# A change to a kernel

A Trainium2 kernel in raw Bass. Each change is traced through the code before it is run; then its result is given, and at the end why.

## The inputs

From the reference program:

~~~python
D_MODEL = 1024
BATCH = 1
SEQ = 1024
DEPTH = 2
N_MIXERS = 3
POOL_WINDOWS = (2, 4, 8, 16)
POOL_GROUPS = len(POOL_WINDOWS)
POOL_GROUP_DIM = D_MODEL // POOL_GROUPS
SGU_CHUNK = 128
SGU_WIDTH = D_MODEL
SGU_HEAD_DIM = 128
SGU_HEADS = SGU_WIDTH // SGU_HEAD_DIM
MLA_HEADS = 16
MLA_Q_LORA = 256
MLA_KV_LORA = 128
MLA_NOPE = 128
MLA_ROPE = 64
MLA_V = 128
ROPE_THETA = 10000.0
Q_BLOCK = 128
D_FF = 4 * D_MODEL
RMS_EPS = 1e-6
LN_EPS = 1e-5
MAX_POS_OFFSET = 4096
N_POOL_LAYERS = len(range(0, DEPTH, N_MIXERS))
N_SGU_LAYERS = len(range(1, DEPTH, N_MIXERS))
N_MLA_LAYERS = len(range(2, DEPTH, N_MIXERS))
DEPTH_2 = 1
GRID_W = 64
HEAD_DIM = 64
D_MIX = D_MODEL
A_HEADS = 8
A_KV_HEADS = 2
B_HEADS = 8
A_WIDTH = A_HEADS * HEAD_DIM
A_KV_WIDTH = A_KV_HEADS * HEAD_DIM
B_WIDTH = B_HEADS * HEAD_DIM
SPLITS = (A_WIDTH, A_KV_WIDTH, A_KV_WIDTH, A_WIDTH, B_WIDTH, B_WIDTH, B_WIDTH, B_WIDTH)
D_IN = sum(SPLITS)
AXIS_DIM = HEAD_DIM // 2
ROPE_PAIRS = AXIS_DIM // 2
def setup_inputs(seed=0):
    out = dict(first_inputs(seed))
    for name, value in second_inputs(seed + 1).items():
        if name != "x":
            out[name + "_2"] = value
    return out
def setup_inputs(seed=0):
    import zlib
    import numpy as np
    out = dict(_drawn_inputs(seed))
    spreads = {}
    factors = {'sgu_ln_g': 4.222,
     'sgu_ln_b': 8.0,
     'sgu_b_s': 2.808,
     'norm_gain_2': 8.0,
     'q_norm_a_2': 8.0,
     'k_norm_a_2': 8.0,
     'na_rpb_2': 35.89,
     'final_norm_gain_2': 7.776}
    for name, (base, spread) in spreads.items():
        noise = np.random.default_rng([zlib.crc32(name.encode()), seed]).standard_normal(out[name].shape)
        drawn = base * np.exp(spread * noise) if base else spread * noise
        out[name] = __import__('jax').numpy.asarray(drawn.astype(out[name].dtype))
    for name, factor in factors.items():
        out[name] = (out[name] * factor).astype(out[name].dtype)
    return out
~~~

## The kernel

This version passes the check below. Parts that the changes do not touch are left out, as marked.

~~~python
import concourse.bass as bass
import numpy as np
from concourse import mybir
F32 = mybir.dt.float32
F32R = mybir.dt.float32r
ALU = mybir.AluOpType
ACT = mybir.ActivationFunctionType
AX_X = mybir.AxisListType.X
P = 128
S = 1024
D = 1024
KT = D // P
NH = 2
H = S // NH
F = 4 * D
UC = 256
UNIT = KT * UC
CHUNKS = F // UC
# ... lines 19 to 23 left out
HD = 64
QT = S // P
GRID = 64
ROWS = S // GRID
NKH, NKW = 8, 16
SLOTS = 8
PAIR = 2 * QT
LAST_SLOT = 0
# ... lines 32 to 44 left out
PRODUCTS = (("S1", "T1", "D", True), ("A11", "B11", "A", True), ("S2", "T2", "B", True), ("S3", "T3", "C", True),
# ... lines 46 to 48 left out
RAW = 8
# ... lines 50 to 60 left out
def neighbourhood(qt):
    first = [min(max(r - NKH // 2, 0), ROWS - NKH) for r in (2 * qt, 2 * qt + 1)]
# ... lines 63 to 72 left out
class Tally:
# ... lines 74 to 87 left out
    def loads(self, n, first=0, ahead=0):
        v = (self.n["v"] // PAIR + 1 + ahead - first) * n
        return self.reg * (self.per["v"] // PAIR * n) + v if self.reg is not None else v
# ... lines 91 to 179 left out
def reach(eng, sem, count):
    if not isinstance(count, int) or count > 0:
        eng.wait_ge(sem, count)
def build(nc, x_in, cols_in, const_in, c_in, ada_w, ada_t, pool_w, sgu_in, sgu_ws, sgu_bs, sgu_out, w1, w2,
          rope_in, mask_in, w_in2, rpb, w_out2, out):
    top = [(nc.sbuf_base + 31) // 32 * 32]
    def sb(name, shape, dt=F32, at=None):
        size = 4 * int(np.prod(shape[1:]))
        where = top[0] if at is None else at
        if at is None:
            top[0] += (size + 31) // 32 * 32
        assert where + size <= nc.sbuf_usable_end, name
        return nc.alloc_sbuf_tensor_at(name, shape, dt, offset=where)
# ... lines 193 to 203 left out
    both = sb("both", [P, 4])
# ... lines 205 to 217 left out
    t_at = top[0]
# ... lines 219 to 223 left out
    acc_at = top[0] = t_at + 16 * S
# ... lines 225 to 229 left out
    m_slot = {"22": sb("slot22", [P, 2, H], at=x_at + 16 * S), "11": sb("slot11", [P, 2, H], at=x_at + 20 * S),
              "21": sb("slot21", [P, 2, H], at=x_at + 28 * S), "12": sb("slot12", [P, 2, H], at=acc_at + 4 * S)}
    m_full = {"22": sb("full22", [P, H], at=x_at + 12 * S), "11": sb("full11", [P, H], at=x_at + 24 * S),
              "21": sb("full21", [P, H], at=acc_at), "12": sb("full12", [P, H], at=acc_at + 2 * S)}
    U1 = sb("U1", [P, H], at=x_at + 14 * S)
    U2 = sb("U2", [P, H], at=x_at + 26 * S)
    first_buf = (sb("first0", [P, 4, H], at=acc_at), sb("first1", [P, 4, H], at=x_at))
    UT = sb("UT", [P, OUTS, H], at=acc_at)
    S_sum = sb("S_sum", [P, H], at=acc_at + 8 * S)
    Vhi = sb("Vhi", [P, 2, KT, P], F32R, at=t_at)
    Vlo = sb("Vlo", [P, 2, KT, P], F32R, at=t_at + 4 * 2 * S)
    ws = sb("ws", [P, KT, P], at=acc_at)
# ... lines 242 to 245 left out
    bstat = sb("bstat", [P, KT, 2, 6], at=t_at)
# ... lines 247 to 249 left out
    PW = sb("PW", [P, UNIT], at=m_at + 32 * S)
# ... lines 251 to 258 left out
    w_at = m_at + 32 * S
    rows = sb("rows", [1, 2, D], at=w_at + 4 * UNIT)
    row2 = sb("row2", [1, 1, D], at=w_at + 12 * UNIT + 4 * D)
    window = sb("window", [P, 4])
    shift = sb("shift", [P, KT])
    QX = nc.dram_tensor("q_heads", (2, 16, HD, S), F32).ap()
    KX = nc.dram_tensor("k_heads", (2, 12, HD, S), F32).ap()
    VX = nc.dram_tensor("v_heads", (12, S, 2, HD), F32).ap()
    NF, NI = 14 * GRID, 9 * GRID
    BX = nc.dram_tensor("position_bias", (8, P, NF + NI), F32).ap()
# ... lines 269 to 271 left out
    squared = [sb(f"TB{i}", [P, H], at=t_at + at * S) for i, at in enumerate((4, 6, 10, 12))]
    rope = sb("rope", [P, 2, S], at=acc_at)
    QN = sb("QN", [P, 2, H], at=x_at + 8 * S)
    RT = sb("RT", [P, 2, H], at=x_at + 12 * S)
    COS = sb("COS", [P, 2, H], at=t_at)
    RF = sb("RF", [P, 2, H], at=x_at + 16 * S)
    HR = sb("HR", [P, 2, 8])
    HX = sb("HX", [P, 4, P], at=t_at + 8 * S)
# ... lines 280 to 283 left out
    KL = sb("KL", [P, 2, S], F32R, at=m_at + 16 * S)
    VT = sb("VT", [P, 2, QT, P], F32R, at=m_at + 24 * S)
    spare = 1 - LAST_SLOT
    bias = (sb("bias0", [P, NF + NI], at=w_at + 4 * UNIT * spare), sb("bias1", [P, NF + NI], at=w_at + 4 * UNIT * (2 + spare)))
# ... lines 288 to 302 stand in the diff
    hidden = nc.dram_tensor("hidden", (CHUNKS, len(SIDES), P, H), F32).ap()
    PS_ALL = nc.alloc_psum_tensor("banks", [P, 8, H], F32)
    A, Dn, B6, B7 = PS_ALL[:, 0:2, :], PS_ALL[:, 2:6, :], PS_ALL[:, 6, :], PS_ALL[:, 7, :]
    SB_, TP, OB = PS_ALL[:, 0:4, :], PS_ALL[:, 4:6, :], PS_ALL[:, 6:8, :]
# ... lines 307 to 309 left out
    def con(name):
        a, b = CONST[name]
        return const[:, a:b]
# ... lines 313 to 318 left out
    def up_bank(i):
        return A[:, i % A_BANKS, :]
    def first_bank(i):
        return PS_ALL[:, (0, 1, 3, 4, 5, 6, 7, 2)[i], :]
    def fast_bank(name, g):
        return PS_ALL[:, {"A": 1, "B": 3, "C": 4, "D": (0, 5)[g % 2]}[name], :]
# ... lines 325 to 335 left out
        slot, at = (base, q) if q < 4 else (1 - base, q - 4)
# ... lines 337 to 351 left out
        s, at = (T.n["u"] + 2 + n % RAW // 4) % STAGES, n % 4 * H
# ... lines 353 to 382 left out
        at = 3 * KT + KH2 + k
# ... lines 384 to 469 left out
    qk_loaded, v_loaded, bias_loaded, raw_loaded = raw_in[0:2], raw_in[2:4], raw_in[4:6], 16 * 2 * 7 * CHUNKS // RAW
    bias_masked, mask_loaded = sem("bias_masked"), raw_in[6]
# ... lines 472 to 474 left out
    pad_zeroed, window_zeroed = sem("pad_zeroed"), sem("window_zeroed")
    t_ready, th_done, tl_done = sem("t_ready"), sem("th_done"), sem("tl_done")
    o_ready, ot_done, os_done, mixed_done = sem("o_ready"), sem("ot_done"), sem("os_done"), sem("mixed_done")
# ... lines 478 to 501 left out
        return ada_t[l].rearrange("(a p) k -> p a k", p=P)[:, cc * KT + 2 * q:cc * KT + 2 * q + 2, :]
    src_pool = pool_w.rearrange("g (k p) n -> p (g k) n", p=P)
    def lagged(u, lag, kind, before):
        w = u - lag
# ... lines 506 to 511 stand in the diff
    def probs_t(x, u, kind, k, m):
        k += neighbourhood(u % QT)[0] // 2 if kind == "B" else 0
        return x[:, (u // 4) % 2, k:k + m, (u % 4) * P:(u % 4 + 1) * P]
    def key_tiles(kind, g):
        return range(KT) if kind == "A" else range(2 * (g % 2), 2 * (g % 2) + 6)
    def piece(n):
        return H if n % H == 0 else n // 2
    def width(kind, u):
        return S if kind == "A" else neighbourhood(u % QT)[1] * GRID
    def nothing(T, *_):
        pass
    def walk(eng, parts):
        do = {**dict.fromkeys(STEPS, nothing), **parts}
        T = Tally()
# ... lines 526 to 531 left out
        def split(src, kind=None):
# ... lines 533 to 560 left out
        T.add(q=KT)
        do["pool"](T)
        T.add(u=21, ada=8, mod=4, w=2, c=1, b=16, g=1, d=16)
# ... lines 564 to 634 left out
        T.add(sp=1)
# ... lines 636 to 638 left out
        T.add(sp=1)
# ... lines 640 to 658 left out
        T.add(c=4)
# ... lines 660 to 675 left out
        T.add(h=2 * KT)
# ... lines 677 to 679 left out
        T.add(sp=1)
# ... lines 681 to 683 left out
        T.add(sp=1)
        norm(4, "blocks")
        ahead = [src_in(w_in2, c) for c in range(1, 13)] + [src_in(w_out2, c) for c in range(4)]
        for T.lead in range(2):
            do["ahead"](T, ahead[T.lead])
        T.lead = 2
# ... lines 690 to 694 left out
        T.add(c=-1)
        do["v_a"](T)
        T.add(a=2, c=1)
        step("silu", nxt(3), dict(a=4), 0)
        stores("vals", 0, P, P)
        T.add(d=8, o=8, ol=8)
# ... lines 701 to 712 left out
        for kind in "AB":
# ... lines 714 to 728 left out
        T.add(x=2 * KT, d=16, h=2 * KT)
# ... lines 730 to 732 left out
    def load_head(eng, T, kind, i, e, what, ahead=0):
        head, kv = heads_of(kind, i, e)
        if what == "v":
            reach(eng, o_ready, T("vg", 2 * e - 2 + 4 * ahead))
            eng.dma_start(VT[:, e].bitcast(F32), VX[bass.ds(kv, 1)]
                          .rearrange("a (k p) s d -> p (a k) (s d)", p=P)).then_inc(v_loaded[e], 16)
            return
        if what == "bias":
            eng.wait_ge(mask_loaded, raw_loaded + 16)
# ... lines 742 to 754 left out
        for s in range(2):
            eng.dma_start(buffer[s * HD:(s + 1) * HD, e, :].bitcast(F32), src[s]).then_inc(qk_loaded[e], 16)
# ... lines 757 to 759 left out
    with block:
        @block.sync
        def _(sync):
# ... lines 763 to 774 left out
            def load_c(row):
                sync.dma_start(X[:, row, :], bass.AP(c_saved.tensor, 0, [[0, P], [1, D]])).then_inc(c_row_in, 16)
# ... lines 777 to 803 left out
            def first_tile(T, l, i):
# ... lines 805 to 808 left out
                sync.dma_start(hidden[i // 4, SIDES.index(side)], first_place(i)).then_inc(f_stored[i // 4][i % 4], 16)
# ... lines 810 to 814 left out
            def store_block(p, g, n):
                b = BLOCKS[n][0]
                sync.wait_ge(m_square, 4 * g + n + 1)
                sync.dma_start(hidden[p + 2, SIDES.index("B" + b)], m_slot[b][:, 0, :]).then_inc(b_stored[b], 16)
# ... lines 819 to 825 left out
            def side_stored(l, p, q):
                name = SIDES[q]
                if p < 2:
                    j = {"B11": 0, "T1": 0, "B21": 1, "T4": 1, "T3": 2, "B22": 3, "T2": 3}[name]
                    sync.wait_ge(f_stored[p][j], 16 * (l * (1 if name == "T3" else 2) + (1 if name[0] == "B" or name == "T3" else 2)))
# ... lines 831 to 1031 left out
        def _(pool):
# ... lines 1033 to 1044 left out
            def add_squares(T, order, i):
# ... lines 1046 to 1057 left out
                before = sq_tile(order, i - 1) if k == 1 else acc_sum
                nc.gpsimd.tensor_tensor(acc_sum, before, sq_tile(order, i), ALU.add).then_inc(sum_done, 1)
            def constant_term():
                pool.wait_ge(const_loaded, 16)
                pool.wait_ge(own_window, 4)
                nc.gpsimd.tensor_tensor(window[:], window[:], con("invc")[:, 15:64:16], ALU.mult).then_inc(own_window, 1)
# ... lines 1064 to 1143 left out
            def project(T, j, gate, first, then=None):
# ... lines 1145 to 1159 left out
                                        ALU.mult).then_inc(cos_done, 1)
            def spatial(T):
                pool.wait_ge(ws_loaded, 32)
                for h in range(KT):
                    nc.gpsimd.tensor_tensor(ws[:, h, :], ws[:, h, :], con("tri"), ALU.mult).then_inc(ws_masked, 1)
# ... lines 1165 to 1171 stand in the diff
                if part == 0:
                    pool.wait_ge(mask_loaded, raw_loaded + 16)
                    pool.wait_ge(bias_loaded[e], raw_loaded + T.loads(16, 4, ahead))
# ... lines 1175 to 1182 stand in the diff
                           ((2, 4, 256, 512), (7, 8, 0, 128), (2, 3, 128, 256)))[g]
                for x in (PTh, PTl):
                    for k0, k1, q0, q1 in outside:
                        nc.gpsimd.memset(x[:, g, k0:k1, q0:q1].bitcast(F32), 0.0).then_inc(window_zeroed, 1)
            def gated(T, g, tile):
                e = g // 2 % 2
                part, hf = slice(e * HD, (e + 1) * HD), g % 2
                reach(pool, mixed_done, T("vg", g))
                pool.wait_ge(os_done, T("vg", g + 1))
                dst = X[part, bass.ds(tile, 1), half(hf)].rearrange("p a n -> p (a n)")
# ... lines 1193 to 1211 stand in the diff
            def tile_of(kind, i, previous):
                return i + (4 if kind == "B" else 0) - (1 if previous else 0)
            def attend_end(T):
                pool.wait_ge(mixed_done, T("vg", -3))
                scale(T, -2, "B")
                pool.wait_ge(probs_scaled, T("v", -1))
                gated(T, -3, KT - 1)
                pool.wait_ge(mixed_done, T("vg", -2))
                scale(T, -1, "B")
# ... lines 1221 to 1227 left out
        def _(act):
# ... lines 1229 to 1231 left out
            def split(T, src):
# ... lines 1233 to 1238 left out
                nc.scalar.activation(Whi[:, T.n["w"] % 2, :], stage[:, s, :], ACT.Copy).then_inc(w_hi, 1)
# ... lines 1240 to 1256 left out
            def deviation(T, order, hf, dual=False):
# ... lines 1258 to 1260 left out
                if dual:
                    nc.scalar.activation(std1[:, hf, :], pair_of(hf, 0), ACT.Sqrt, scale=1.0 / D,
                                         bias=epsc[:, 0:1]).then_inc(std1_ready, 1)
                    act.wait_ge(both_ready, hf + 1)
                source = both[:] if dual else stats(hf, order)[:, 0:4]
                nc.scalar.activation(std[:], source, ACT.Sqrt, scale=1.0 / D,
                                     bias=epsc[:, 2:3] if dual else epsc[:, 0:1]).then_inc(std_ready, 1)
            def norm_hi(T, which, n):
# ... lines 1269 to 1271 left out
                nc.scalar.activation(Hhi[:, k, half(hf)], normed_tile(which, n), ACT.Identity, bias=shift).then_inc(hi_done, 1)
# ... lines 1273 to 1275 left out
            def opening(T):
# ... lines 1277 to 1281 left out
                for hf in range(NH):
                    act.wait_ge(x_sum, hf + 1)
                    nc.scalar.activation(std1[:, hf, :], stats(hf)[:, 0:4], ACT.Sqrt, scale=1.0 / D,
                                         bias=epsc[:, 0:1]).then_inc(x_std, 1)
# ... lines 1286 to 1290 left out
            def copy_row(cc):
                act.wait_ge(row_ready, cc + 1)
                act.wait_ge(unit_done, 4 * cc + 4)
                for h in range(2):
                    nc.scalar.activation((rows[0:1, cc, half(h)] if cc < 2 else row2[0:1, 0, half(h)]),
                                         row_bank(cc, h), ACT.Copy).then_inc(row_copied, 1)
            def scaled(n):
                k = pooled_tile(n)
                act.wait_ge(po_ready, n + 1)
                nc.scalar.activation(PG[:, k, :], PO[:, k, :], ACT.Identity, scale=gain[:, 0, k:k + 1],
                                     bias=shift[:, k:k + 1]).then_inc(pooled_g, 1)
            def pool(T):
# ... lines 1303 to 1314 left out
                for h in range(2):
                    at = slice(h * UNIT // 2, (h + 1) * UNIT // 2)
                    nc.scalar.activation(Whi[:, 1, at], stage[:, 20 % STAGES, at], ACT.Copy).then_inc(w_hi, 1)
# ... lines 1318 to 1332 left out
            def pass_hi(T, l, t, base, q):
# ... lines 1334 to 1336 left out
                if PRODUCTS[q][0] in ("S1", "S3", "S2", "S4"):
                    act.wait_ge(ps_sums, 4 * n + ("S1", "S3", "S2", "S4").index(PRODUCTS[q][0]) + 1)
                nc.scalar.activation(pass_columns(t, operand_at(base, q, t)[0]), pass_source(T, t, q), ACT.Copy).then_inc(ps_hi, 1)
            def right_hi(T, l, p, q):
                n = len(SIDES) * p + q
                act.wait_ge(raw_in[n % RAW], 16 * (len(SIDES) * CHUNKS // RAW * l + n // RAW + 1))
                nc.scalar.activation(right_side(SIDES[q], p % KH2)[0], raw_tile(T, n), ACT.Copy).then_inc(raw_hi, 1)
            def passes(T, gate, l, t, base, then):
                o = PASSES[t][0]
                steps = right_steps(t)
                for q in order_of(t):
                    act.wait_ge(pass_done, done_by(l, t, q))
                    if q == 1 and t == FIRST_PASS[o]:
                        if t == 2:
                            act.wait_ge(t_stored["T3"], 16 * PAIRS * (l + 1))
                        nc.scalar.activation(UT[:, o, :], fast_bank("A", t), ACT.Copy).then_inc(u_begun, 1)
# ... lines 1353 to 1359 left out
                    if t == NPASS - 1 and q == 3:
                        s = T.n["u"] % STAGES
                        act.wait_ge(stage_in[s], T.fill() * 16)
                        nc.scalar.activation(Whi[:, T.n["w"] % 2, :], stage[:, s, :], ACT.Copy).then_inc(w_hi, 1)
# ... lines 1364 to 1381 left out
            def combine(T, l, name):
                for k in range(KH2 if name in SUMS else 0):
# ... lines 1384 to 1389 left out
                    nc.scalar.activation(right_side(name, k)[0], sum_place(name, k), ACT.Identity,
                                         bias=sum_shift(l, name, k)).then_inc(sums_hi, 1)
# ... lines 1392 to 1398 left out
            def operand_hi(T, g, base, q):
# ... lines 1400 to 1402 left out
                if PRODUCTS[q][0] in ("S1", "S3", "S2", "S4"):
                    act.wait_ge(w_sums, 4 * g + ("S1", "S3", "S2", "S4").index(PRODUCTS[q][0]) + 1)
                nc.scalar.activation(columns_of(operand_at(base, q)[0]), operand_source(s, q), ACT.Copy).then_inc(op_hi, 1)
# ... lines 1406 to 1425 left out
            def fast(T, l, p, base, unit, last):
# ... lines 1427 to 1440 left out
                nc.scalar.activation(U1[:], fast_bank("A", g), ACT.Copy).then_inc(first_copied, 1)
# ... lines 1442 to 1460 left out
            def gates(T, j):
                if j == 3:
                    act.wait_ge(unit_done, T("u", -1))
                for hf in range(NH):
                    for f in range(FT):
# ... lines 1466 to 1470 left out
                        nc.scalar.activation(X[:, j * FT + f, half(hf)], A[:, i % 2, :], ACT.Gelu).then_inc(a_free, 1)
            def normalise_v(T):
                act.wait_ge(v_norm, 1)
                nc.scalar.activation(vstd[:], mv[:, :, 1], ACT.Sqrt, scale=1.0, bias=epsc[:, 1:2]).then_inc(v_std, 1)
# ... lines 1475 to 1477 left out
            def upper_half(T, j):
# ... lines 1479 to 1482 left out
                for h in range(2):
                    nc.scalar.activation(WShi[:, h, :], ws[:, 2 * j + h, :], ACT.Copy).then_inc(hi_done, 1)
                    nc.scalar.activation(Vhi[:, h], V[:, :, (2 * j + h) * P:(2 * j + h + 1) * P],
                                         ACT.Copy).then_inc(hi_done, 1)
            def resplit(T):
                act.wait_ge(a_ready, T("a"))
                for hf in range(NH):
                    for k in range(KT):
                        act.wait_ge(d_free, T("d", 4 * (k // 2) + 2 * (k % 2) + hf + 1 - 2 * KT))
                        nc.scalar.activation(Hhi[:, k, half(hf)], X[:, k, half(hf)], ACT.Copy).then_inc(hi_done, 1)
            def upper(hf, ks):
                for k in ks:
                    nc.scalar.activation(Hhi[:, k, half(hf)], X[:, k, half(hf)], ACT.Copy).then_inc(hi_done, 1)
            def split_x(T, hf):
                if hf == 0:
                    act.wait_ge(mixed_done, T("vg", -1))
                    upper(0, LAST_SPLIT[7:])
                else:
                    upper(1, LAST_SPLIT[:7])
                    act.wait_ge(mixed_done, T("vg"))
                    upper(1, LAST_SPLIT[7:])
            def last_unit(T, c):
                act.wait_ge(max_done, T("v"))
                act.wait_ge(o_ready, T("vg"))
                act.wait_ge(stage_in[T.n["u"] % STAGES], T.fill() * 16)
                nc.scalar.activation(last_weights(c)[0], stage[:, T.n["u"] % STAGES, :], ACT.Copy).then_inc(w_hi, 1)
# ... lines 1509 to 1521 left out
            def heads(T, what, j, nf):
                for i in range(2 * nf):
# ... lines 1524 to 1532 left out
                    nc.scalar.activation(copies[r % len(copies)][:], head_bank(r), ACT.Copy).then_inc(head_copied, 1)
# ... lines 1534 to 1539 left out
            def head_std(r):
                if r >= 0:
                    act.wait_ge(ss_ready, r + 1)
                    reach(act, hx_own, r - 1)
                    nc.scalar.activation(HR[:, r % 2, :], Dn[:, 0, 0:8], ACT.Sqrt, scale=1.0 / HD,
                                         bias=epsc[:, 0:1]).then_inc(sd_done, 1)
            def head_hi(T, r, i):
                if r >= 0:
                    act.wait_ge(rf_done, r + 1)
                    nc.scalar.activation(OH[:, slot_for(T, i, 2 if r < 8 else 8), :], RF[:, r % 2, :], ACT.Copy).then_inc(out_hi, 1)
            def plain(T, what, head):
                for i in range(4):
                    slot = slot_for(T, i)
                    act.wait_ge(d_ready, T("d", i + 1))
                    nc.scalar.activation(OH[:, slot, :], Dn[:, i, :], ACT.Copy,
                                         scale=HD ** -0.5 if what == "q" else 1.0).then_inc(out_hi, 1)
            def v_a(T):
                for hf in range(NH):
                    act.wait_ge(a_ready, T("a", hf + 1))
                    nc.scalar.activation(VF[:, hf, :], A[:, hf, :], ACT.Copy).then_inc(a_free, 1)
# ... lines 1560 to 1562 left out
            def vals(T, head, at, n, tokens=range(QT)):
                for i in tokens:
                    slot = slot_for(T, i)
                    act.wait_ge(d_ready, T("d", i + 1))
                    nc.scalar.activation(OH[:, slot, 0:n], Dn[:, i % 4, 0:n], ACT.Copy).then_inc(out_hi, 1)
            def silu(T, j):
                for i in range(4):
                    hf, f = i // 2, i % 2
                    act.wait_ge(a_ready, T("a", i + 1))
                    if j > 0:
                        act.wait_ge(out_lo, T.n["r"])
                    nc.scalar.activation(X[:, j * FT + f, half(hf)], A[:, i % 2, :], ACT.Silu).then_inc(a_free, 1)
                    if j == 0 and i == 0:
# ... lines 1576 to 1588 stand in the diff
                for g, first, m in banks(width(kind, u)):
                    act.wait_ge(t_ready, T("v2", 2 * u + g + 1))
                    if u % 4 == 0:
                        reach(act, o_ready, T("vg", u // 4 - 1))
                    nc.scalar.activation(probs_t(PTh, u, kind, first, m), TP[:, g, 0:m * P]
                                         .rearrange("p (k q) -> p k q", q=P), ACT.Copy).then_inc(th_done, 1)
# ... lines 1595 to 1613 stand in the diff
                probs_hi(T, -1, "B")
                lower_half(T, -2)
                upper(0, LAST_SPLIT[2:5])
                act.wait_ge(o_ready, T("vg"))
                upper(0, LAST_SPLIT[5:7])
                lower_half(T, -1)
# ... lines 1620 to 1625 left out
        def _(dve):
# ... lines 1627 to 1633 left out
            def ada(T, l, cc, q):
# ... lines 1635 to 1641 left out
                for h in range(2):
                    part, at = stage[:, s, h * D:(h + 1) * D], 2 * q + h
                    ins = nc.vector.tensor_tensor_reduce(out=part, in0=part, in1=c_row(l, cc), scale=1.0, scalar=0.0,
# ... lines 1645 to 1654 left out
            def weights_lo(T, u, w, first, after):
                if first == 0:
                    dve.wait_ge(w_hi, T("w", 1 + w - T.n["w"]))
                at = slice(first * UNIT // 2, after * UNIT // 2)
# ... lines 1659 to 2049 left out
            def lower_half(T, hf, k):
                dve.wait_ge(hi_done, T("h", hf * KT + k + 1))
                nc.vector.tensor_tensor(Hlo[:, k, half(hf)], X[:, k, half(hf)],
                                        Hhi[:, k, half(hf)].bitcast(F32), ALU.subtract).then_inc(lo_done, 1)
# ... lines 2054 to 2130 left out
            def head_invert(r):
                if r >= 0:
# ... lines 2133 to 2136 left out
                    nc.vector.tensor_copy(HX[:].rearrange("p t (h d) -> p (t h) d", d=HD),
                                          HR[:, r % 2, :].unsqueeze(2).broadcast_to([P, 8, HD])).then_inc(hx_done, 1)
# ... lines 2139 to 2158 left out
            def plain(T, what, head):
                for i in range(4):
                    slot = (T.n["o"] + i) % SLOTS
                    dve.wait_ge(out_hi, T("o", i + 1))
                    nc.vector.scalar_tensor_tensor(out=OL[:, slot, :], in0=Dn[:, i, :],
                                                   scalar=HD ** -0.5 if what == "q" else 1.0,
# ... lines 2165 to 2177 left out
            def row_maxima(T, u, kind, n):
                at = u % 4
                if kind == "A":
                    dve.wait_ge(s_ready, T("v", u + 1))
                    scores = SB_[:, 2 * (u % 2):2 * (u % 2) + 2, :].rearrange("p b n -> p (b n)")[:, 0:n]
                else:
                    first, rows = neighbourhood(u % QT)
                    b0 = (first - 2 * (u % QT) + 6) * GRID if rows == NKH else NF
                    if u % QT == 0:
                        dve.wait_ge(bias_masked, T.masked(u // QT))
                    dve.wait_ge(s_ready, T("v", u + 1))
                    reach(dve, exp_done, T("v", u - 1))
# ... lines 2190 to 2196 stand in the diff
                    return
                reach(dve, exp_done, T("v", u - 3))
                nc.vector.tensor_reduce(neg_max[:, at:at + 1], scores, AX_X, ALU.max, negate=True).then_inc(max_done, 1)
            def invert_sum(T, u):
                dve.wait_ge(exp_done, T("v", u + 1))
                reach(dve, probs_scaled, T("v", u - 3))
                nc.vector.reciprocal(rden[:, u % 4:u % 4 + 1], den[:, u % 4:u % 4 + 1]).then_inc(rd_done, 1)
            def probs_lo(T, u, kind):
                for g, first, m in banks(width(kind, u)):
                    dve.wait_ge(th_done, T("v2", 2 * u + g + 1))
                    nc.vector.tensor_tensor(probs_t(PTl, u, kind, first, m),
                                            TP[:, g, 0:m * P].rearrange("p (k q) -> p k q", q=P),
                                            probs_t(PTh, u, kind, first, m).bitcast(F32), ALU.subtract).then_inc(tl_done, 1)
            def whole_output(T, g):
                e = g // 2 % 2
# ... lines 2212 to 2242 stand in the diff
                           normalise_v=normalise_v, mix=mix, resplit=resplit, project=project,
                           split_x=split_x, last_unit=last_unit, last=last,
                           heads=heads, v_a=v_a, silu=silu, vals=vals, plain=plain, attend=attend,
                           attend_end=attend_end))
        @block.tensor
        def _(pe):
# ... lines 2249 to 2288 left out
            def along_columns(bank, values=rstd):
                for t in range(4):
                    ins = nc.tensor.matmul(bank[:, t * P:(t + 1) * P], values[:, t:t + 1].broadcast_to([P, P]),
                                           con("ident"), start=True, stop=True)
# ... lines 2293 to 2308 left out
            def turn_rows(cc):
                pe.wait_ge(row_copied, 2 * cc + 2)
                row = rows[0:1, cc] if cc < 2 else row2[0:1, 0]
# ... lines 2312 to 2423 left out
            def fast(T, l, p, base, unit, last):
                g = T.n["f"]
                for q, (_, side, bank, first) in enumerate(PRODUCTS):
# ... lines 2427 to 2433 left out
                    if p == 0 and side[0] == "T":
                        pe.wait_ge(sums_lo, 16 * l + KH2 * (SUMS.index(side) + 1))
# ... lines 2436 to 2451 left out
            def passes(T, gate, l, t, base, then):
                n = NPASS * l + t
                o, p0, p1 = PASSES[t]
                for q in order_of(t):
                    _, side, bank, first = PRODUCTS[q]
# ... lines 2457 to 2467 left out
                    else:
# ... lines 2469 to 2474 left out
                        if q == 2:
                            pe.wait_ge(evicted, evicted_by(l, t - 1, "B"))
# ... lines 2477 to 2579 left out
            def last(T):
                for i in range(2 * KT):
# ... lines 2582 to 2585 left out
                    if i == 0:
                        pe.wait_ge(r1_own, 1)
                        for hf in range(NH):
                            along_columns(A[:, hf, :], std1[:, hf, :]).then_inc(r1_ready, 1)
                    if i == 2:
                        reach(pe, std_ready, T("n"))
                    if i == 9:
                        pe.wait_ge(os_done, T("vg"))
# ... lines 2594 to 2651 left out
                        ins = nc.tensor.matmul(B6[:, t * P:(t + 1) * P], HX[:, t, :], con("ident"),
                                               start=True, stop=True)
                    ins.then_inc(hs_ready, 1)
            def rotate(r):
                if r >= 0:
                    pe.wait_ge(qn_done, r + 1)
                    reach(pe, rf_done, r)
                    nc.tensor.matmul(B7, con("rot"), QN[:, r % 2, :], start=True, stop=True).then_inc(rot_ready, 1)
            def plain(T, what, head):
                project(T, 0, None, False)
            def v_a(T):
                for hf in range(NH):
                    reach(pe, a_free, T("a", hf - A_BANKS + 1))
                    for k in range(KT):
                        ins = product(A[:, hf, :], weights(T, k * UC + P),
# ... lines 2667 to 2686 left out
            def turn_values(T, hf):
                pe.wait_ge(a_free, T("a", hf - 1))
                for t in range(4):
                    reach(pe, d_free, T("d", 4 * hf + t - D_BANKS + 1))
                    nc.tensor.transpose(Dn[:, t, 0:P], VF[:, hf, t * P:(t + 1) * P], con("ident")).then_inc(d_ready, 1)
# ... lines 2692 to 2703 left out
            def scores(T, u, kind, n, before):
                e, qt = u // QT, u % QT
                k0 = 0 if kind == "A" else neighbourhood(qt)[0] * GRID
                if qt == 0:
                    pe.wait_ge(qk_loaded[e], raw_loaded + T.loads(6 * 16))
                if (kind if u >= 2 else before) == "B":
# ... lines 2710 to 2718 left out
                ins.then_inc(s_ready, 1)
            def turn(T, u, kind, zeroed=0):
                pe.wait_ge(probs_scaled, T("v", u + 1))
                reach(pe, pad_zeroed, zeroed)
                for g, first, m in banks(width(kind, u)):
# ... lines 2724 to 2736 stand in the diff
                    reach(pe, window_zeroed, zeroed)
                tiles = key_tiles(kind, g)
                todo = [(k, x) for k in tiles for x in (PTh, PTl)]
                n = len(todo) // 4
                for k, x in todo[n * part_of:n * part_of + n]:
                    ins = nc.tensor.matmul(OB[:, g % 2, :], VT[:, e, k, :], x[:, g % 2, k, :],
                                           start=k == tiles[0] and x is PTh, stop=k == tiles[-1] and x is PTl)
                if part_of == 3:
# ... lines 2745 to 2760 stand in the diff
                        pe.wait_ge(unit_done, T("u"))
                        last_part(T, 0, 0, 2)
                    outputs(T, w, "B")
            walk(pe, dict(start=start, v_a=v_a, opening=opening, norm=norm,
# ... lines 2765 to 2771 left out
def constants():
    ident = np.eye(P, dtype=np.float32)
# ... lines 2774 to 2783 left out
    return np.concatenate([ident, tri, pairs, rot, invc.reshape(P, 64)], axis=1)
def rope_tables():
    t = np.arange(S)
    inv = np.float32(10000.0) ** (-np.arange(16, dtype=np.float32) * np.float32(2.0 / 32))
    row = (t // GRID).astype(np.float32)[:, None] * inv
    column = (t % GRID).astype(np.float32)[:, None] * inv
    ang = np.concatenate([row, row, column, column] * 2, axis=1).T
# ... lines 2791 to 2799 left out
    both = np.concatenate([full.reshape(P, -1), inner.reshape(P, -1)], axis=1)
# ... lines 2801 to 2805 left out
    two = lambda v: np.concatenate([v.reshape(-1), v.reshape(-1)])
# ... lines 2807 to 2836 left out
~~~

## The check

Each version is built for the chip and then run in the instruction-level simulator with its race detector on. The run must end, and the outputs must be finite and agree with the reference within bounds. A version can fail by a data race, a semaphore race, a deadlock, NaN or inf, wrong values, a read of memory that it has not written, or a refusal by the build. The simulator fills memory that was never written with NaN and refuses most reads of bytes that still belong to an earlier tile. The race detector takes semaphore waits and drains, with what follows from them, as order. Queue order serves between TensorE's matmuls and transposes, except in the row-tile case below; on another engine it does not order a compute instruction's write after an earlier compute instruction's read, whatever the distance. It also counts as data races, when nothing orders them, two engines on one PSUM bank and 32-partition quadrant, reads included; two matmuls from different row tiles of one tiling mode into one bank and quadrant; and two Pool instructions in which different Q7 cores both read or both write the same 16 partitions, the cores being counted from each operand's start partition. A wait on an engine's compute instruction covers its earlier compute instructions. Most reads of SBUF or PSUM bytes last written under another tensor's name are refused, padding included.

## Change 1, to the kernel above

~~~diff
--- before.py
+++ after.py
@@ -288,15 +288,16 @@
     mask = sb("mask", [P, NF + NI], at=acc_at + 9 * S // 2)
     W4hi = sb("W4hi", [P, 2, UNIT], F32R, at=m_at)
     W4lo = sb("W4lo", [P, 2, UNIT], F32R, at=m_at + 8 * UNIT)
-    SC = sb("biased", [P, 2, NI], at=t_at + 8 * S)
     PE_ = sb("probs", [P, 2, S], at=t_at)
+    PB = sb("near_probs", [P, 4, NI + HD], at=t_at)
+    SC = sb("biased", [P, 2, NI], at=t_at + 16 * (NI + HD))
     neg_max = sb("neg_max", [P, 4])
     top_score = sb("top_score", [P, 2])
     den = sb("den", [P, 4])
     rden = sb("rden", [P, 4])
     PTh = sb("PTh", [P, 2, QT, H], F32R, at=h_at)
     PTl = sb("PTl", [P, 2, QT, H], F32R, at=h_at + 4 * KT * S)
-    OT = sb("OT", [P, 2, H], at=acc_at - 7 * S // 2)
+    OT = [sb(f"OT{i}", [P, H], at=w_at + 4 * UNIT * (spare + 2 * i) + 4 * (NF + NI)) for i in range(2)]
     OS = sb("OS", [P, 2, H], at=acc_at + S // 2)
     c_saved = nc.dram_tensor("c_saved", (1, D), F32).ap()
     x_saved = nc.dram_tensor("x_saved", (D, S), F32).ap()
@@ -506,6 +507,15 @@
         if w >= 0:
             return [(w, kind)]
         return [(w, before)] if before else []
+    def delayed(u, lag, kind, before):
+        old, new = u - lag - (before == "B"), u - lag - (kind == "B")
+        return ([(old, before)] if before and old < 0 else []) + ([(new, kind)] if new >= 0 else [])
+    def probs(u, kind):
+        return PE_[:, u % 2, :] if kind == "A" else PB[:, u % 4, :]
+    def freed(u, kind, first):
+        if kind == "B":
+            return (-2 if u == 0 else 0) if first and u < 4 else 2 * u - 6
+        return 2 * u - 2
     def banks(n):
         tiles = (n + P - 1) // P
         return [(0, 0, tiles // 2), (1, tiles // 2, tiles - tiles // 2)]
@@ -1165,7 +1175,7 @@
             def scale(T, u, kind):
                 pool.wait_ge(rd_done, T("v", u + 1))
                 pool.sem_inc(sums_seen, 1)
-                row = PE_[:, u % 2, 0:width(kind, u)]
+                row = probs(u, kind)[:, 0:width(kind, u)]
                 nc.gpsimd.tensor_scalar(out=row, in0=row, scalar1=rden[:, u % 4:u % 4 + 1], scalar2=1.0,
                                         op0=ALU.mult, op1=ALU.mult).then_inc(probs_scaled, 1)
             def mask_bias(T, e, part, ahead=0):
@@ -1175,8 +1185,8 @@
                 at = slice(part * (NF + NI) // MASK_PARTS, (part + 1) * (NF + NI) // MASK_PARTS)
                 nc.gpsimd.tensor_tensor(bias[e][:, at], bias[e][:, at], mask[:, at], ALU.add).then_inc(bias_masked, 1)
             def zero_pad(T, u):
-                reach(pool, t_ready, T("v2", 2 * u - 2))
-                nc.gpsimd.memset(PE_[:, u % 2, NI:NI + HD], 0.0).then_inc(pad_zeroed, 1)
+                reach(pool, t_ready, T("v2", freed(u, "B", True)))
+                nc.gpsimd.memset(PB[:, u, NI:NI + HD], 0.0).then_inc(pad_zeroed, 1)
             def zero_window(T, g):
                 reach(pool, o_ready, T("vg", g - 1))
                 outside = (((4, 6, 0, 256), (5, 6, 256, 384), (0, 1, 384, 512)),
@@ -1193,19 +1203,21 @@
                 nc.gpsimd.tensor_tensor(dst, OS[part, g % 2, :], dst, ALU.mult).then_inc(mixed_done, 1)
             def attend(T, kind, i, before, last):
                 for u in range(PAIR):
-                    if u % 4 == 1:
-                        reach(pool, mixed_done, T("vg", (u - 9) // 4))
+                    for w, k in delayed(u, 10, kind, before):
+                        if w % 4 == 3:
+                            reach(pool, mixed_done, T("vg", w // 4 + 1))
                     for w, k in lagged(u, 2, kind, before):
                         scale(T, w, k)
-                    if kind == "B" and before == "A" and u < 2:
+                    if kind == "B" and before == "A" and u < 4:
                         zero_pad(T, u)
                     if kind == "B" and before == "A" and u in (5, 9):
                         zero_window(T, u // 4 - 1)
-                    if kind == "B" and u in (5, 6, 7):
-                        mask_bias(T, 1, u - 5)
-                    if (kind == "B") != last and u in (13, 14, 15):
-                        mask_bias(T, 0, u - 13, ahead=1)
-                    for w, k in lagged(u, 9, kind, before):
+                    if kind == "B" and u in (3, 6, 7):
+                        mask_bias(T, 1, (3, 6, 7).index(u))
+                    rounds = (12, 14, 15) if kind == "B" else (13, 14, 15)
+                    if (kind == "B") != last and u in rounds:
+                        mask_bias(T, 0, rounds.index(u), ahead=1)
+                    for w, k in delayed(u, 9, kind, before):
                         if w % 4 == 3:
                             pool.wait_ge(probs_scaled, T("v", u - 1))
                             gated(T, w // 4, tile_of(kind, i, w < 0))
@@ -1576,13 +1588,13 @@
                         head_hi(T, 9, -1)
                     if j == 0 and i < 2:
                         vals(T, 0, P, P, range(4 * i, 4 * i + 4))
-            def exp(T, u, kind, n):
+            def exp(T, u, kind, n, first=False):
                 act.wait_ge(max_done, T("v", u + 1))
-                reach(act, t_ready, T("v2", 2 * u - 2))
+                reach(act, t_ready, T("v2", freed(u, kind, first)))
                 scores = SB_[:, 2 * (u % 2):2 * (u % 2) + 2, :].rearrange("p b n -> p (b n)")[:, 0:n]
                 if kind == "B":
                     scores = SC[:, u % 2, 0:n]
-                nc.scalar.activation(PE_[:, u % 2, 0:n], scores, ACT.Exp, bias=neg_max[:, u % 4:u % 4 + 1],
+                nc.scalar.activation(probs(u, kind)[:, 0:n], scores, ACT.Exp, bias=neg_max[:, u % 4:u % 4 + 1],
                                      scale=-1.0 if kind == "B" else 1.0,
                                      accum_out=den[:, u % 4:u % 4 + 1]).then_inc(exp_done, 1)
             def probs_hi(T, u, kind):
@@ -1595,19 +1607,21 @@
             def lower_half(T, g):
                 act.wait_ge(o_ready, T("vg", g + 1))
                 reach(act, os_done, T("vg", g - 1))
-                nc.scalar.activation(OT[0:HD, g % 2, :], OB[HD:P, g % 2, :], ACT.Copy).then_inc(ot_done, 1)
+                nc.scalar.activation(OT[g % 2][0:HD, :], OB[HD:P, g % 2, :], ACT.Copy).then_inc(ot_done, 1)
             def attend(T, kind, i, before, last):
                 for u in range(PAIR):
-                    for w, k in lagged(u, 8, kind, before):
+                    for w, k in delayed(u, 8, kind, before):
                         if w % 4 == 3:
                             lower_half(T, w // 4)
-                    for w, k in lagged(u, 3, kind, before):
+                    for w, k in delayed(u, 3, kind, before):
                         probs_hi(T, w, k)
                     for w, k in lagged(u, 1, kind, before):
-                        exp(T, w, k, width(k, w))
+                        exp(T, w, k, width(k, w), before == "A")
             def attend_end(T):
+                lower_half(T, -3)
+                probs_hi(T, -4, "B")
+                exp(T, -1, "B", width("B", -1))
                 probs_hi(T, -3, "B")
-                exp(T, -1, "B", width("B", -1))
                 probs_hi(T, -2, "B")
                 act.wait_ge(mixed_done, T("vg", -4))
                 upper(0, LAST_SPLIT[:2])
@@ -2190,7 +2204,7 @@
                     m = piece(n)
                     scores = SC[:, u % 2, 0:n].rearrange("p (b n) -> p b n", n=m)
                     bank = SB_[:, 2 * (u % 2):2 * (u % 2) + n // m, 0:m]
-                    nc.vector.memset(top_score[:, 1:2], 0.0)
+                    nc.vector.memset(top_score[:, u % 2:u % 2 + 1], 0.0)
                     nc.vector.tensor_tensor_reduce(out=scores, in0=bank, in1=bias[u // QT % 2][:, b0:b0 + n].rearrange("p (b n) -> p b n", n=m), scale=-1.0,
                                                    scalar=3e38, op0=ALU.add, op1=ALU.min,
                                                    accum_out=neg_max[:, at:at + 1]).then_inc(max_done, 1)
@@ -2212,31 +2226,38 @@
                 part = slice(e * HD, (e + 1) * HD)
                 dve.wait_ge(ot_done, T("vg", g + 1))
                 reach(dve, mixed_done, T("vg", g - 1))
-                nc.vector.tensor_tensor(OS[part, g % 2, :], OB[0:HD, g % 2, :], OT[0:HD, g % 2, :],
+                nc.vector.tensor_tensor(OS[part, g % 2, :], OB[0:HD, g % 2, :], OT[g % 2][0:HD, :],
                                         ALU.add).then_inc(os_done, 1)
             def attend(T, kind, i, before, last):
                 dve.wait_ge(a_free, T("a"))
                 for u in range(PAIR):
-                    for w, k in lagged(u, 2, kind, before):
-                        invert_sum(T, w)
+                    if kind == "A":
+                        for w, k in lagged(u, 2, kind, before):
+                            invert_sum(T, w)
                     for w, k in lagged(u, 1, kind, before):
                         row_maxima(T, w, k, width(k, w))
-                    for w, k in lagged(u, 3, kind, before):
+                    if kind == "B":
+                        for w, k in lagged(u, 2, kind, before):
+                            invert_sum(T, w)
+                    for w, k in delayed(u, 3, kind, before):
                         probs_lo(T, w, k)
-                    for w, k in lagged(u, 8, kind, before):
+                    for w, k in delayed(u, 8, kind, before):
                         if w % 4 == 3:
                             whole_output(T, w // 4)
             def attend_end(T):
+                row_maxima(T, -1, "B", width("B", -1))
                 invert_sum(T, -2)
-                row_maxima(T, -1, "B", width("B", -1))
+                probs_lo(T, -4, "B")
+                whole_output(T, -3)
+                invert_sum(T, -1)
                 probs_lo(T, -3, "B")
-                invert_sum(T, -1)
                 probs_lo(T, -2, "B")
                 lower(T, 0, 0, 2)
                 probs_lo(T, -1, "B")
                 whole_output(T, -2)
                 lower(T, 0, 2, 7)
                 whole_output(T, -1)
+                dve.wait_ge(os_done, T("vg"))
             walk(dve, dict(start=start, prepare=prepare, ada=ada, fetched_ada=ada, mods=mods, weights_lo=weights_lo,
                            opening=opening, norm=norm, pool=pool, passes=passes, values=values,
                            combine=combine, ops=ops, fast=fast,
@@ -2724,13 +2745,13 @@
                     reach(pe, tl_done, T("v2", 2 * u + g - 1))
                     for k in range(m):
                         a = (first + k) * P
-                        ins = nc.tensor.transpose(TP[:, g, k * P:(k + 1) * P], PE_[:, u % 2, a:a + P], con("ident"))
+                        ins = nc.tensor.transpose(TP[:, g, k * P:(k + 1) * P], probs(u, kind)[:, a:a + P], con("ident"))
                     ins.then_inc(t_ready, 1)
             def outputs(T, w, kind, zeroed=0):
                 g, part_of = w // 4, w % 4
                 e = g // 2 % 2
                 if w % QT == 0:
-                    pe.wait_ge(v_loaded[e], raw_loaded + T.loads(16))
+                    pe.wait_ge(v_loaded[e], raw_loaded + T.loads(16, ahead=-1 if w < 0 else 0))
                 if part_of == 0:
                     reach(pe, os_done, T("vg", g - 1))
                     pe.wait_ge(tl_done, T("v2", 8 * g + 8))
@@ -2745,16 +2766,16 @@
                     ins.then_inc(o_ready, 1)
             def attend(T, kind, i, before, last):
                 for u in range(PAIR):
-                    for w, k in lagged(u, 3, kind, before):
-                        turn(T, w, k, zeroed=w + 1 if kind == "B" and before == "A" and 0 <= w < 2 else 0)
+                    for w, k in delayed(u, 3, kind, before):
+                        turn(T, w, k, zeroed=w + 1 if kind == "B" and before == "A" and 0 <= w < 4 else 0)
                     scores(T, u, kind, width(kind, u), before)
-                    for w, k in lagged(u, 7, kind, before):
+                    for w, k in delayed(u, 7, kind, before):
                         outputs(T, w, k, zeroed=6 * (w // 4 + 1) if kind == "B" and before == "A" and 0 <= w < 8 else 0)
             def attend_start(T):
                 pe.wait_ge(a_free, T("a"))
                 pe.wait_ge(d_free, T("d"))
             def attend_end(T):
-                for w in range(-7, 0):
+                for w in range(-8, 0):
                     if w < -4:
                         turn(T, w + 4, "B")
                     if w == -4:
~~~

### Trace

1. Hunks in order.
 - Tensors: `SC` moves to `t_at + 16 * (NI + HD)`. `PB` [P,4,640] is new at `t_at`. `OT` becomes two [P,H] tensors behind the bias buffers.
 - Helpers `delayed`, `probs`, `freed` are added.
 - Pool: `scale`, `zero_pad`, the `mixed_done` wait, and the rounds of `mask_bias` and `gated` change.
 - ACT: `exp`, `lower_half`, `attend`, `attend_end` change.
 - DVE: the `top_score` column, `whole_output`, the order in `attend`, `attend_end`, and a last wait on `os_done` change.
 - PE: `turn` source, `outputs` wait count, lags, and `range(-8, 0)` change.

2. Space. NI = 576 and NF = 896. `PB` is 4*640*4 = 10240 bytes. `SC` covers 10240 to 14848 past `t_at`, and the region holds 16384. Each bias buffer is 4*1472 = 5888 bytes in an 8192-byte slot (4*UNIT). OT0 lies at w_at+14080 to 16128, below 16384. OT1 lies at w_at+30464 to 32512, below 32768. Both clear the bias bytes. `top[0]` does not grow through the `at=` tensors.

3. Does `delayed` skip or repeat a unit? For A to B with lag 3: u=0,1,2 give -3,-2,-1; u=3 gives nothing (old 0, new -1); u=4 gives 0. For B to B, old and new are both u-4, so u=0 gives -4 and u=15 gives 11. For A to A it equals `lagged`. Each unit is visited once.

4. Is a `PB` slot free before `exp` writes it? `freed` gives 2u-6, which is two `t_ready` per unit through unit u-4, the last user of slot u%4. At the A to B change, `PE_` slots are bytes 0-4095 and 4096-8191. PB[0] (0-2559) needs A unit -2: count -2. PB[1] (2560-5119) and PB[2] need both units: count 0. PB[3] (7680-10239) also waits 0. A transposed unit was scaled earlier (`probs_scaled`), so Pool's access is covered. For w=-1 with kind A the value is -4, which is unit -3, the last user of that parity. These counts are exact.

5. Pads. A width of 576 makes five tiles and reads 640 columns. Columns 576-639 of all four slots are set by `zero_pad` for u<4, and `turn` waits `pad_zeroed` w+1 for w<4. `exp` writes at most 576 columns, so the zeros last through later rounds, under the name `near_probs`. `zero_pad(1)` waits for turn(-1), which needs scale(-1), issued just before it on Pool. No cycle arises.

6. Small buffers. `exp(u)` overwrites `den[u%4]`. It waits `max_done` u+1, and invert_sum(u-4) precedes row_maxima(u) on DVE, so the wait covers it. `rden` waits `probs_scaled` u-3. `SC[u%2]` is rewritten after `exp_done` u-1, which is exp(u-2). The printed lines show no reader of `top_score`.

7. Steady B round, engine by engine:
 - PE at u: turn(u-4) needs scale(u-4), done at Pool u-2, and probs_lo(u-5), done at DVE u-1.
 - DVE at u: row_maxima(u-1) needs exp(u-3); invert_sum(u-2) needs exp(u-2), done at ACT u-1.
 - ACT at u: exp(u-1) needs turn(u-5).
 - Outputs of w=4g run at u=4g+8 after probs_lo(4g+3) at u=4g+7.
 - probs_hi(4g+8) at u=4g+12 follows outputs(4g+3) at u=4g+11.
 All point backwards.

8. Pool's `mixed_done` wait. In A, w=u-10 is 3 at u=13 and gives count 1; the old (13-9)//4 is also 1. In B, `gated` for w=3 is at u=13 and the wait at u=14. Leftovers w=-9,-5,-1 are gated at 1,5,9 and awaited at 2,6,10. The last round leaves groups -3,-2,-1, as `attend_end` expects.

9. `v_loaded`. In B, w=-8 now falls in the next round's u=0, or in `attend_end`. `ahead=-1` turns v//16+1 into the previous round's number. e = (-2//2)%2 = 1, the correct buffer. The next V1 load waits `o_ready` T("vg", 0), so it cannot land before groups -2 and -1 are read.

10. Tail. PE does turn(-4)/outputs(-8) through turn(-1)/outputs(-5), then -4 to -1. ACT: lower_half(-3), probs_hi(-4), exp(-1). DVE: row_maxima(-1), invert_sum(-2), probs_lo(-4), whole_output(-3), invert_sum(-1). scale(-1) waits rd_done(-1). Before it, gated(-3) needs os_done of -3, which needs outputs(-9) from the final round. turn(-1) then follows. The chain ends without a cycle, and every unit occurs once.

11. Could moving `mask_bias` to u=3 and u=12 hang? Bias1 is last read by row_maxima(-1), at DVE u=0, and bias0 by row_maxima(7), at u=8, so the buffers are free in time. If the bias load were queued behind the V1 load (`o_ready` through group -1, PE u=7), Pool at u=3 would withhold scale(3) and PE could not reach u=7. That queue order is in lines left out. The printed lines show no such order, so this stays a residual doubt.

12. `OT` reuse. ACT waits `os_done` g-1 before OT[g%2], covering group g-2. DVE reads after `ot_done` g+1. Both read operands start at partition 0, one in PSUM and one in SBUF, which the Trainium skill permits: it allows VectorE one PSUM tensor input. The first `OT` write follows `o_ready`, after PE's projections have read the weight slots. In the last phase, DVE's later low-half writes over OT1 would be a write after its own read; the added `dve.wait_ge(os_done, T("vg"))` closes that. ACT's write over OT0 would need os_done of group -2. `split_x(0)` supplies it through mixed_done T("vg", -1), but its place relative to `last_unit` is left out.

13. Weighing. Slots, counts, pads and tail all agree. The riskiest new access is exp of B units 0 to 3 over the A probabilities, closed by `freed` with -2 and 0. The doubts left are the load queue order against `mask_bias`, and ACT's late weight write over OT0; neither is shown as a fault by printed lines. The forecast is that the version passes, with a hang as the likeliest alternative.

Verdict before the run: it passes the check (chance of passing: 77 in 100).

### Result

The version passed the check. It also gave the right result on a Trainium2 chip.

## Why change 1 passed

A near version failed with a data race:

~~~text
RaceCondition: Serialization hazard (Pool instruction with Q7 core 4 reading SBUF partitions 64-79 then Pool instruction with Q7 core 0 reading SBUF partitions 64-79): the earlier instruction is Pool instruction #372 and engine Pool is only synchronized with Pool instructions through #371 when the current instruction issues; two Q7 cores both reading, or both writing, the same 16 SBUF partitions at the same time can corrupt data and hang the Pool engine (seen on trn2 hardware). Make the Pool engine wait for the earlier instruction's completion before it issues the current one.
Earlier instruction:
[cut]
~~~

From that version to this one:

~~~diff
--- before.py
+++ after.py
@@ -1213,8 +1213,9 @@
                     if kind == "B" and before == "A" and u in (5, 9):
                         zero_window(T, u // 4 - 1)
-                    if kind == "B" and u in (5, 6, 7):
-                        mask_bias(T, 1, u - 5)
-                    if (kind == "B") != last and u in (13, 14, 15):
-                        mask_bias(T, 0, u - 13, ahead=1)
+                    if kind == "B" and u in (3, 6, 7):
+                        mask_bias(T, 1, (3, 6, 7).index(u))
+                    rounds = (12, 14, 15) if kind == "B" else (13, 14, 15)
+                    if (kind == "B") != last and u in rounds:
+                        mask_bias(T, 0, rounds.index(u), ahead=1)
                     for w, k in delayed(u, 9, kind, before):
                         if w % 4 == 3:
@@ -2257,4 +2258,5 @@
                 lower(T, 0, 2, 7)
                 whole_output(T, -1)
+                dve.wait_ge(os_done, T("vg"))
             walk(dve, dict(start=start, prepare=prepare, ada=ada, fetched_ada=ada, mods=mods, weights_lo=weights_lo,
                            opening=opening, norm=norm, pool=pool, passes=passes, values=values,
~~~

The easiest place to break is Pool's order between `mask_bias` and `gated`. `mask_bias` covers all partitions from start 0, so core 4 serves 64-79. `gated` with `e` = 1 starts at partition 64, so core 0 serves 64-79. The rule comes from the message: two cores reading, or both writing, the same 16 partitions need a completion wait.

`delayed` now puts the leftovers of a B round after B at u = 1, 5 and 9; w = -5 and -1 give `e` = 1. Before `gated`, `pool.wait_ge(probs_scaled, T("v", u - 1))` covers everything through this round's `scale`. The near version issued `mask_bias(T, 1, u - 5)` at u = 5, after that `scale` and before `gated`. So #371 is likely `scale`, #372 `mask_bias`, and the current instruction `gated` of group -2.

Here `if kind == "B" and u in (3, 6, 7):` leaves u = 5 free, and the `scale` wait at u = 5 covers the mask of u = 3. After A the upper-half gates fall at u = 4 and 8, also free of masks. In the other direction, `reach(pool, mixed_done, T("vg", w // 4 + 1))` stands before the next `scale`. The move from 13 to 12 matters less: w = 3 has `e` = 0, the same core map.

The trace in hindsight. The forecast was right, but no step tests the Q7 core overlap that broke the near version. Step 8 comes closest: it places the leftovers at "1,5,9" (true when the round before is B) and finds the `mixed_done` waits, but checks counts, not start partitions. Step 11 tests the moved masks only for a hang.

Step 4 is false where it says "PB[1] (2560-5119) and PB[2] need both units": PB[2] is bytes 5120-7679, inside the second `PE_` slot (4096-8191), so it needs unit -1 alone. Count 0 still covers it.

Steps 11 and 12 left doubts resting on left-out lines: the load queue order and the weight write over OT0. The pass shows neither as a hang or race in the simulator.

To carry over. When a Pool schedule's lags change, list per round every full-partition Pool instruction between the last instruction that a completion wait covers and one that starts at partition 64; the list must be empty. The wait may stand after such an instruction and still not cover it, as at u = 5 in the near version. Do the same in the other direction.
